# A change to a kernel

A Trainium2 kernel in raw Bass for eight cores. Each change is traced through the code before it is run; then its result is given, and at the end why.

## The inputs

From the reference program:

~~~python
D_MODEL = 1024
BATCH = 8
SEQ = 2048
DEPTH = 1
DEC_BATCH = 128
DEC_SEQ = 1
PAST_LEN = 16384
D_MIX = 2 * D_MODEL
SSD_WIDTH = (3 * D_MIX) // 4
SSD_HEAD_DIM = 64
SSD_HEADS = SSD_WIDTH // SSD_HEAD_DIM
SSD_GROUPS = 4
SSD_HEADS_PER_GROUP = SSD_HEADS // SSD_GROUPS
SSD_STATE = 64
SSD_CONV_W = 4
SSD_CHUNK = 128
CONV_DIM = SSD_WIDTH + 2 * SSD_GROUPS * SSD_STATE
POOL_WIDTH = D_MIX - SSD_WIDTH
POOL_WINDOWS = (2, 4, 8, 16)
POOL_GROUPS = len(POOL_WINDOWS)
POOL_GROUP_DIM = POOL_WIDTH // POOL_GROUPS
POOL_MAX = max(POOL_WINDOWS)
D_FF = 128 * ((8 * D_MODEL // 3 + 127) // 128)
FFN_CONV_W = 3
IN_COLS = SSD_WIDTH + CONV_DIM + SSD_HEADS + POOL_WIDTH
EPS = 1e-6
def setup_inputs(seed: int = 0) -> dict:
    key = jax.random.key(seed)
    ks = jax.random.split(key, 24)
    f32 = jnp.float32
    L = DEPTH
    def nrm(k, shape, scale):
        return jax.random.normal(k, shape, f32) * scale
    dt0 = jnp.exp(jax.random.uniform(ks[10], (L, SSD_HEADS), f32, math.log(1e-3), math.log(1e-1)))
    return {
        "x_prompt": nrm(ks[0], (BATCH, SEQ, D_MODEL), 1.0),
        "x_sample": nrm(ks[1], (DEC_BATCH, DEC_SEQ, D_MODEL), 1.0),
        "state_ssm": nrm(ks[2], (L, DEC_BATCH, SSD_HEADS, SSD_HEAD_DIM, SSD_STATE), 0.1),
        "state_conv": nrm(ks[3], (L, DEC_BATCH, SSD_CONV_W - 1, CONV_DIM), 1.0),
        "state_pool": nrm(ks[4], (L, DEC_BATCH, POOL_MAX - 1, POOL_WIDTH), 1.0),
        "state_ffn_conv": nrm(ks[5], (L, DEC_BATCH, FFN_CONV_W - 1, 2 * D_FF), 1.0),
        "norm1_w": 1.0 + nrm(ks[6], (L, D_MODEL), 0.02),
        "w_in": nrm(ks[7], (L, D_MODEL, IN_COLS), D_MODEL ** -0.5),
        "conv_w": nrm(ks[8], (L, SSD_CONV_W, CONV_DIM), SSD_CONV_W ** -0.5),
        "conv_b": nrm(ks[9], (L, CONV_DIM), 0.02),
        "dt_bias": dt0 + jnp.log(-jnp.expm1(-dt0)),
        "a_log": jnp.log(jax.random.uniform(ks[11], (L, SSD_HEADS), f32, 1.0, 16.0)),
        "d_skip": 1.0 + nrm(ks[12], (L, SSD_HEADS), 0.1),
        "ssd_norm_w": 1.0 + nrm(ks[13], (L, SSD_WIDTH), 0.02),
        "pool_w": nrm(ks[14], (L, POOL_GROUPS, POOL_GROUP_DIM, POOL_GROUP_DIM), POOL_GROUP_DIM ** -0.5),
        "pool_scale": 1.0 + nrm(ks[15], (L, POOL_WIDTH), 0.1),
        "w_out": nrm(ks[16], (L, D_MIX, D_MODEL), D_MIX ** -0.5),
        "norm2_w": 1.0 + nrm(ks[17], (L, D_MODEL), 0.02),
        "w_up": nrm(ks[18], (L, D_MODEL, 2 * D_FF), D_MODEL ** -0.5),
        "ffn_conv_w": nrm(ks[19], (L, FFN_CONV_W, 2 * D_FF), FFN_CONV_W ** -0.5),
        "ffn_conv_b": nrm(ks[20], (L, 2 * D_FF), 0.02),
        "w_down": nrm(ks[21], (L, D_FF, D_MODEL), D_FF ** -0.5),
        "final_norm_w": 1.0 + nrm(ks[22], (D_MODEL,), 0.02),
    }
~~~

## The kernel

This version passes the check below. Parts that the changes do not touch are left out, as marked.

~~~python
import contextlib
import numpy as np
import concourse.bass as bass
import concourse.mybir as mybir
from concourse.bass_utils import run_bass_kernel_spmd
F32 = mybir.dt.float32
BF16 = mybir.dt.bfloat16
AF = mybir.ActivationFunctionType
ALU = mybir.AluOpType
AX = mybir.AxisListType
NCORES = 8
D = 1024
SEQ = 2048
NS = 16
H = 24
P = 64
NST = 64
G = 4
SSDW = 1536
CONVD = 2048
POOLW = 512
DFF = 2816
INC = 4120
EPS = 1e-6
# ... lines 25 to 28 left out
NEGBIG = -30000.0
class Signal:
    def __init__(self, nc, stack, name, table, step=1):
        self.sem = stack.enter_context(nc.semaphore(name))
        self.table = table.setdefault(name, {})
        self.step = step
        self.count = 0
    def did(self, *event):
        self.count += self.step
        self.table[event] = self.count
        return self.sem, self.step
    def after(self, *event):
        return self.sem, self.table.get(event, 1)
    def total(self):
        return self.sem, max(self.table.values(), default=1)
def bc(ap, shape):
    return ap.to_broadcast(list(shape))
def build_pass(table):
    nc = bass.Bass("TRN2", target_bir_lowering=False)
    def dram(name, shape, kind, dt=F32):
        return nc.dram_tensor(name, list(shape), dt, kind=kind).ap()
    EI, EO = "ExternalInput", "ExternalOutput"
# ... lines 51 to 90 left out
    def signal(name, step=1):
        return Signal(nc, st, name, table, step)
    def sb(stack, name, shape, dt=F32):
        return stack.enter_context(nc.sbuf_tensor(name, list(shape), dt))
    ps = st.enter_context(nc.psum_tensor("ps", [128, 8, 512], F32))
    ident = sb(st, "ident", [128, 128])
    identb = sb(st, "identb", [128, 128], BF16)
    tri = sb(st, "tri", [128, 128])
    ones = sb(st, "ones", [128, 128])
    negtri = sb(st, "negtri", [128, 128], BF16)
    tri16 = sb(st, "tri16", [128, 128], BF16)
# ... lines 102 to 112 left out
    def cw(k, c):
        return vecA[:, 16 + k * 16 + c:17 + k * 16 + c]
    def cb(c):
        return vecA[:, 80 + c:81 + c]
    def fw(k, c):
        return vecB[:, k * 44 + c:k * 44 + c + 1]
    def fb(c):
        return vecB[:, 132 + c:133 + c]
# ... lines 121 to 156 left out
    ssd_mm = signal("ssd_mm")
    ssd_act = signal("ssd_act")
    ssd_dve = signal("ssd_dve")
    ssd_pool = signal("ssd_pool")
# ... lines 161 to 168 left out
    dt_act = signal("dt_act")
    dt_dve = signal("dt_dve")
# ... lines 171 to 209 left out
    WA = sb(ws, "WA", [128, 8 * INC + 16 * D], BF16)
# ... lines 211 to 250 left out
    PC = 16
    NIT = 3 * (P // PC)
# ... lines 253 to 259 left out
    with nc.Block() as block:
# ... lines 261 to 355 left out
            def rstd(col, n, rows, ev):
                e.activation(col, col, AF.Ln, scale=1.0 / n, bias=eps_t[0:rows, :]).then_inc(*smp_act.did(ev, "ln"))
                e.wait_ge(*smp_act.after(ev, "ln"))
                e.activation(col, col, AF.Exp, scale=-0.5).then_inc(*smp_act.did(ev, "rstd"))
# ... lines 360 to 413 left out
        def _(e):
            e.wait_ge(*const_made.after("tri"))
            e.tensor_copy(identb[:], ident[:]).then_inc(*const_dve.did("identb"))
            e.tensor_copy(tri16[:], tri[:]).then_inc(*const_dve.did("tri16"))
# ... lines 418 to 438 left out
            def bcw(k):
                return bc(cw3[:, k, :].unsqueeze(2), [128, 16, NS])
# ... lines 441 to 472 left out
            e.tensor_tensor(Tb[:, 0, :], B_r[:], C_r[:], ALU.mult).then_inc(*smp_dve.did("bc"))
            e.wait_ge(*smp_dve.after("bc"))
            e.tensor_reduce(cb_r[:], Tb[:, 0, :], AX.X, ALU.add).then_inc(*smp_dve.did("cb_r"))
            for i in range(NIT):
# ... lines 477 to 482 left out
            e.wait_ge(*smp_dve.after("state_y", NIT - 1))
            e.tensor_tensor(y_r[:], y_r[:], bc(dec_r[:].unsqueeze(2), [128, 3, P]), ALU.mult).then_inc(*smp_dve.did("y_dec"))
            e.wait_ge(*smp_dve.after("y_dec"))
            e.scalar_tensor_tensor(y_r[:].rearrange("p s d -> p (s d)"), dtx_r[:].rearrange("p s d -> p (s d)"),
                                   cb_r[:, 0:1], y_r[:].rearrange("p s d -> p (s d)"),
                                   ALU.mult, ALU.add).then_inc(*smp_dve.did("y_r"))
            e.tensor_tensor(dtx_s[:].rearrange("p (h d) -> p h d", h=H),
                            xbc_tok[:, 0:SSDW].rearrange("p (h d) -> p h d", h=H),
                            bc(D_bc[0:NS, :].unsqueeze(2), [NS, H, P]), ALU.mult).then_inc(*smp_dve.did("xD"))
            e.wait_ge(*y_tok_ld.after())
            e.wait_ge(*smp_dve.after("xD"))
# ... lines 494 to 497 left out
            e.tensor_tensor(ycatTs[:, 0:12, :], ps[:, 2, 0:12 * NS].rearrange("p (k t) -> p k t", k=12),
                            bc(ssdw.unsqueeze(2), [128, 12, NS]), ALU.mult).then_inc(*smp_dve.did("ycat"))
            e.wait_ge(*xs_in_ld.after("res"))
            for hh in range(2):
# ... lines 502 to 592 left out
    pst = contextlib.ExitStack()
    xin = sb(pst, "xin", [128, D])
    hnT = [sb(pst, f"hnT{i}", [128, 8, T1], BF16) for i in range(2)]
    Rst = [sb(pst, f"Rst{i}", [128, 3 + T1]) for i in range(4)]
    Acc = [sb(pst, f"Acc{i}", [128, T1]) for i in range(6)]
    xc = [sb(pst, f"xc{i}", [128, 4, T1], BF16) for i in range(2)]
    halo = sb(pst, "halo", [128, 16, 3])
    x_tok = [sb(pst, f"x_tok{i}", [128, 2, SSDW], BF16) for i in range(2)]
    BT16 = sb(pst, "BT16", [128, 2, T1], BF16)
    Cz = [sb(pst, f"Cz{i}", [128, 4, T1], BF16) for i in range(2)]
    Bz = [sb(pst, f"Bz{i}", [128, 2, 4, 128], BF16) for i in range(2)]
    V = sb(pst, "V", [128, 4, 15 + T1])
    SA = [sb(pst, f"SA{g}", [128, 15 + T1]) for g in range(2)]
    SB = [sb(pst, f"SB{g}", [128, 15 + T1]) for g in range(2)]
    mT16 = sb(pst, "mT16", [128, 4, T1], BF16)
    dt_tok = [sb(pst, f"dt_tok{i}", [128, 2 * H]) for i in range(2)]
    lndt = [sb(pst, f"lndt{i}", [128, 2 * H]) for i in range(2)]
    sm = [sb(pst, f"sm{i}", [128, 3, 2 * H]) for i in range(2)]
    nacum = [sb(pst, f"nacum{i}", [128, 2 * H]) for i in range(2)]
    dtA = sb(pst, "dtA", [128, 2 * H])
    dtA16 = [sb(pst, f"dtA16{i}", [128, 2, 2 * H], BF16) for i in range(2)]
    w2 = [sb(pst, f"w2{i}", [128, 2 * H]) for i in range(2)]
    cdecH = [sb(pst, f"cdecH{i}", [128, 2, 12]) for i in range(2)]
    xw = sb(pst, "xw", [128, SSDW], BF16)
    CBsb = sb(pst, "CBsb", [128, 4, 128], BF16)
    EM = [sb(pst, f"EM{i}", [128, 4, 128], BF16) for i in range(4)]
    zy = [sb(pst, f"zy{i}", [128, SSDW]) for i in range(2)]
    y1b = sb(pst, "y1b", [128, SSDW], BF16)
    ss = [sb(pst, f"ss{i}", [128, 5]) for i in range(2)]
    junkB = sb(pst, "junkB", [128, 384], BF16)
    Dmat = sb(pst, "Dmat", [128, H, 128], BF16)
    H32 = sb(pst, "H32", [128, 768])
    H16 = sb(pst, "H16", [128, 768], BF16)
    ycatS = sb(pst, "ycatS", [128, 12, 128], BF16)
    ycatP = sb(pst, "ycatP", [128, 4, T1], BF16)
    xres = sb(pst, "xres", [128, D])
    L = 15 + T1
    NCH = SEQ // 128
    SUMS = []
    WIN = []
    for g in range(4):
        cur, lo = V[:, g, :], 0
# ... lines 635 to 641 left out
    LASTSUM = [0, 2, 5, 9]
    GPOS = (0, 1, 2, 3, 4, 6, 8, 10, 11, 12)
    ZPOS = (5, 7, 9)
    SLOTS = range(-4, NCH + 1)
    def heads(v, n):
        return bc(v.unsqueeze(2), [128, n, P])
    def is_chunk(c):
        return 0 <= c < NCH
    def next_tile(c):
        t = c // 2 + 1
        return t if 0 <= t < NT1 else None
    def proj_place(c, pos):
        n = 13 * (c + 4) + pos
        m = n - 2
        while m >= 0:
            pc, pp = m // 13 - 4, m % 13
            if (pp in ZPOS and is_chunk(pc + 1)) or (pp in GPOS and next_tile(pc) is not None):
                return 4 + n % 2, (pc, pp)
            m -= 2
        return 4 + n % 2, None
    def y_bank(c, b):
        return (3 * c + b) % 2
    def wait(e, sig, *event):
        if event in sig.table:
            e.wait_ge(*sig.after(*event))
    with nc.Block() as block:
# ... lines 668 to 682 left out
        def gate_mm(e, c, b):
            if not is_chunk(c + 1):
                return
            t, j = (c + 1) // 2, (c + 1) % 2
            bank, held = proj_place(c, ZPOS[b])
            if held:
                wait(e, proj_free, *held)
            for kc in range(8):
                m = e.matmul(ps[:, bank, :], hnT[t % 2][:, kc, j * 128:(j + 1) * 128],
                             w_in_sb[:, kc, b * 512:(b + 1) * 512], start=kc == 0, stop=kc == 7)
            m.then_inc(*proj_mm.did(c, ZPOS[b]))
        def decay_mm(e, c, k):
            if not is_chunk(c):
                return
            t, j = c // 2, c % 2
            if k == 0:
                wait(e, dt_dve, t, "lo")
                wait(e, res_dve, c - 2, 1)
            elif k == 1:
                wait(e, res_dve, c - 2, 0)
            else:
                wait(e, ssd_act, c, "E", k - 2)
            for h in range(4 * k, 4 * k + 4):
                A = ps[:, 2 + k % 2, (h % 4) * 128:(h % 4 + 1) * 128]
                hj = j * H + h
                e.matmul(A, bc(dtA16[t % 2][:, 0, hj:hj + 1], [128, 128]), tri16[:], start=True, stop=False)
                e.matmul(A, bc(dtA16[t % 2][:, 1, hj:hj + 1], [128, 128]), tri16[:], start=False, stop=False)
                m = e.matmul(A, identb[:], negtri[:], start=False, stop=True)
            m.then_inc(*ssd_mm.did(c, "decay", k))
        def yoff_mm(e, c, b):
            if not is_chunk(c):
                return
            t, j = c // 2, c % 2
            if b == 0:
                wait(e, ssd_act, c - 1, "H16")
                wait(e, init_pool, "H16")
                wait(e, chan_act, t, 15, 1)
                if j == 0:
                    wait(e, dt_dve, t, "acum")
                else:
                    wait(e, win_act, t, 3)
            elif b == 1:
                wait(e, cb_act, c)
            else:
                wait(e, ssd_dve, c, "y1b", 0)
            col = b * 512
            while col < (b + 1) * 512:
                g = col // 384
                n = min((g + 1) * 384, (b + 1) * 512) - col
                src = (g // 2) * 384 + col - g * 384
                m = e.matmul(ps[:, 6 + b % 2, col - b * 512:col - b * 512 + n],
                             Cz[t % 2][:, g, j * 128:(j + 1) * 128], H16[:, src:src + n])
                col += n
            m.then_inc(*ssd_mm.did(c, "yoff", b))
        def yadd_mm(e, c, b):
            if not is_chunk(c):
                return
            n = 3 * c + b - 2
            wait(e, ssd_dve, c, "y1b", b)
            wait(e, y_dve, n // 3, "gated", n % 3)
            e.matmul(ps[:, y_bank(c, b), :], identb[:], y1b[:, b * 512:(b + 1) * 512], start=True, stop=False,
                     skip_group_check=True).then_inc(*ssd_mm.did(c, "yadd", b))
        def ydiag_mm(e, c, k):
            if not is_chunk(c):
# ... lines 747 to 751 left out
            if j == 0 and k == 0:
                wait(e, chan_act, t, "tok", 2)
            wait(e, ssd_dve, c, "M", k)
            for h in range(4 * k, 4 * k + 4):
                yo = ps[:, y_bank(c, b), h % 8 * 64:(h % 8 + 1) * 64]
                xh = x_tok[t % 2][:, j, h * 64:(h + 1) * 64]
                e.matmul(yo, EM[(6 * c + k) % 4][:, h % 4, :], xh, start=False, stop=False, skip_group_check=True)
                m = e.matmul(yo, Dmat[:, h, :], xh, start=False, stop=h % 8 == 7, skip_group_check=True)
            m.then_inc(*ssd_mm.did(c, "ydiag", k))
        def state_mm(e, c, jj):
            if not is_chunk(c):
                return
            t, j = c // 2, c % 2
            wait(e, ssd_dve, c, "y1b", 2 - jj)
            wait(e, chan_dve, t, "Bz")
            wait(e, ssd_pool, c, "xw")
            for a in range(2):
                g = 2 * jj + a
                m = e.matmul(ps[:, 6 + jj, 0:384], Bz[t % 2][:, j, g, :], xw[:, g * 384:(g + 1) * 384],
                             start=a == 0, stop=a == 1)
            m.then_inc(*ssd_mm.did(c, "state", jj))
        def y_transpose(e, c, b):
            if not is_chunk(c):
# ... lines 775 to 789 left out
        def out_proj(e, c, hh):
            if not is_chunk(c):
                return
            j = c % 2
            if hh == 0:
                wait(e, y_dve, c, "ycat", 2)
                wait(e, win_act, c // 2, 3)
            for kc in range(16):
                lhs = ycatS[:, kc, :] if kc < 12 else ycatP[:, kc - 12, j * 128:(j + 1) * 128]
                m = e.matmul(ps[:, 3 - hh, :], lhs, w_out_sb[:, kc, hh * 512:(hh + 1) * 512], start=kc == 0, stop=kc == 15)
            m.then_inc(*out_mm.did(c, hh))
        def hn_transpose(e, c, half):
# ... lines 802 to 804 left out
            if half == 0:
                wait(e, norm_act, c, "xn")
                wait(e, hn_dve, c - 1, 0)
                wait(e, ssd_dve, s, "state", 0)
                wait(e, chan_act, s // 2 + 1, "tok", 2 * (s % 2))
            else:
                wait(e, hn_dve, c - 1, 1)
                wait(e, ssd_dve, s, "state", 1)
            for i in range(4):
                kc = half * 4 + i
                m = e.transpose(ps[:, 6 + half, i * 128:(i + 1) * 128], xin[:, kc * 128:(kc + 1) * 128], ident[:])
            m.then_inc(*hn_tr.did(c, half))
        def chan_transpose(e, c, q):
# ... lines 818 to 821 left out
            if q % 2 == 0:
                wait(e, ssd_dve, c, "state", 0)
                wait(e, dt_dve, t, "bias") if q else wait(e, dt_dve, t - 1, "acum")
            else:
                wait(e, hn_dve, c + 4, 1)
# ... lines 827 to 832 left out
        def small_mm(e, c):
# ... lines 834 to 844 left out
            else:
                wait(e, chan_act, t, "tok", 2)
                wait(e, dt_dve, t, "dtA")
                e.matmul(ps[:, 6, 0:2 * H], tri[:], dtA[:])
                e.matmul(ps[:, 6, 2 * H:4 * H], ones[:], dtA[:]).then_inc(*dt_mm.did(t, "acum"))
        def pool_proj(e, c, half):
# ... lines 851 to 853 left out
            if half == 0:
                wait(e, win_dve, t)
                wait(e, chan_act, t + 1, "tok", 1)
                wait(e, hn_dve, c + 4, 1)
                wait(e, ssd_dve, c, "state", 1)
            else:
                wait(e, dt_dve, t + 1, "bias")
                wait(e, ssd_dve, c, "state", 0)
            for g in (2 * half, 2 * half + 1):
                m = e.matmul(ps[:, 7 - half, (g % 2) * T1:(g % 2 + 1) * T1], pw16[:, g, :], mT16[:, g, :])
            m.then_inc(*pool_mm.did(t, half))
        def cb_mm(e, c):
            if not is_chunk(c):
                return
            t, j = c // 2, c % 2
            wait(e, chan_act, t, 15, 1)
            wait(e, chan_act, t, 13)
            wait(e, win_act, t, 1) if j else wait(e, chan_dve, t, "Bz")
            wait(e, ssd_dve, c - 1, "state", 1)
            for g in range(4):
                m = e.matmul(ps[:, 7, g * 128:(g + 1) * 128], BT16[:, g // 2, j * 128:(j + 1) * 128],
                             Cz[t % 2][:, g, j * 128:(j + 1) * 128])
            m.then_inc(*cb_mmed.did(c))
        @block.tensor
        def _(e):
# ... lines 879 to 925 left out
            for q in range(4):
                if q < 2:
                    e.wait_ge(*ssd_dve.after(NCH - 1, "state", q))
                else:
                    e.wait_ge(*tail_act.after("conv", q - 2))
# ... lines 931 to 939 left out
            for q in range(6):
                e.wait_ge(*(ssd_dve.after(NCH - 1, "state", 1) if q < 2 else tail_act.after("state", q - 2)))
                e.wait_ge(*y_dve.after(NCH - 1, "gated", 2))
                e.transpose(ps[:, q % 2, 0:128], H32[:, q * 128:(q + 1) * 128], ident[:]).then_inc(*tail_pe.did("state", q))
        def exp_sums(e, c):
            if c % 2 or not is_chunk(c):
                return
            t = c // 2
            s = sm[t % 2][:].rearrange("p a h -> p (a h)")
            wait(e, dt_dve, t, "nacum")
            e.activation(s, s, AF.Exp).then_inc(*ssd_act.did(t, "sm"))
        def decay_exp(e, c, k):
            if not is_chunk(c):
                return
            t, j = c // 2, c % 2
            n = 6 * c + k - 4
            wait(e, ssd_mm, c, "decay", k)
            wait(e, ssd_mm, n // 6, "ydiag", n % 6)
            for h in range(4 * k, 4 * k + 4):
                hj = j * H + h
                m = e.activation(EM[(6 * c + k) % 4][:, h % 4, :], ps[:, 2 + k % 2, (h % 4) * 128:(h % 4 + 1) * 128],
                                 AF.Exp, bias=nacum[t % 2][:, hj:hj + 1], scale=1.0)
            m.then_inc(*ssd_act.did(c, "E", k))
        def group_tap(e, c, i):
            t = next_tile(c)
            if t is None:
                return
            gi, pos = 10 * (c % 2) + i, GPOS[i]
            bank, _held = proj_place(c, pos)
            wait(e, proj_mm, c, pos)
            if gi >= 16:
                wait(e, win_pool, t, "shift")
                wait(e, init_pool, "V")
                e.activation(V[:, gi - 16, 15:15 + T1], ps[:, bank, 0:T1], AF.Copy).then_inc(*proj_free.did(c, pos))
                return
            n = 16 * t + gi
            wait(e, conv_dve, n - 4, 2)
            wait(e, conv_pool, n - 4, "save")
            e.activation(Rst[n % 4][:, 3:3 + T1], ps[:, bank, 0:T1], AF.Copy).then_inc(*conv_act.did(n, "raw"))
            m = n - 6
            wait(e, chan_act, m // 16, m % 16, *((1,) if m % 16 >= 14 else ()))
            e.activation(Acc[n % 6][:], ps[:, bank, 0:T1], AF.Copy, scale=cw(3, gi)).then_inc(*proj_free.did(c, pos))
        def group_silu(e, c, i):
            t = next_tile(c)
# ... lines 984 to 988 left out
            if gi >= 14:
                wait(e, ssd_mm, 2 * t - 3, "yoff", 2)
                wait(e, cb_mmed, 2 * t - 3)
                wait(e, init_pool, "Cz")
                for a in range(2):
                    sl = slice(a * 64, (a + 1) * 64)
                    e.activation(Cz[t % 2][sl, 2 * (gi - 14) + a, :], Acc[n % 6][sl, :], AF.Silu,
                                 bias=cb(gi)[sl, :]).then_inc(*chan_act.did(t, gi, a))
                return
            if q == 3:
# ... lines 999 to 1001 left out
            else:
                m = 3 * t + q - 2
                wait(e, chan_tr, m // 3, m % 3)
                dst = xc[(3 * t + q) % 2][:, gi % 4, :]
            e.activation(dst, Acc[n % 6][:], AF.Silu, bias=cb(gi)).then_inc(*chan_act.did(t, gi))
        def chan_tok(e, c, q):
            t = next_tile(c)
            if t is None or q == 3:
                return
            wait(e, chan_tr, t, q)
            wait(e, ssd_mm, 2 * t - 3, "ydiag", 5)
            wait(e, ssd_pool, 2 * t - 3, "xw")
            e.activation(x_tok[t % 2][:, :, q * 512:(q + 1) * 512],
                         ps[:, 6 + q % 2, :].bitcast(BF16).rearrange("p (j x) -> p j x", j=2),
                         AF.Copy).then_inc(*chan_act.did(t, "tok", q))
        def hn_square(e, c):
            if not is_chunk(c):
                return
            e.wait_ge(*xin_ld.after(c))
            wait(e, norm_act, c - 1, "sq")
            wait(e, y_act, c - 5, "sq", 1)
            wait(e, y_act, c - 6, "yn")
            wait(e, y_dve, c - 6, "yn")
            wait(e, norm_act, c - 2, "xn")
            e.activation(junk[:], xin[:], AF.Square, scale=D ** -0.5, accum_out=ss[c % 2][:, 4:5]).then_inc(*norm_act.did(c, "sq"))
        def rstd(e, c):
            cols = slice(0 if is_chunk(c - 1) else 4, 5 if is_chunk(c + 4) else 4)
            if cols.start == cols.stop:
                return
            s = ss[c % 2][:, cols]
            wait(e, y_act, c - 1, "sq", 1)
            wait(e, y_dve, c - 1, "sq", 3)
            wait(e, norm_act, c + 4, "sq")
            e.activation(s, s, AF.Ln, bias=eps_t[:], scale=1.0).then_inc(*norm_act.did(c, "ln"))
            e.wait_ge(*norm_act.after(c, "ln"))
            e.activation(s, s, AF.Exp, scale=-0.5).then_inc(*norm_act.did(c, "rstd"))
        def hn_scale(e, c):
            if not is_chunk(c):
                return
            wait(e, norm_act, c - 4, "rstd")
            e.activation(xin[:], xin[:], AF.Copy, scale=ss[c % 2][:, 4:5]).then_inc(*norm_act.did(c, "xn"))
        def y_scale(e, c, g):
            if not is_chunk(c):
                return
            wait(e, norm_act, c + 1, "rstd")
            yg = zy[c % 2][:, g * 384:(g + 1) * 384]
            e.activation(yg, yg, AF.Copy, scale=ss[(c + 1) % 2][:, g:g + 1]).then_inc(*y_act.did(c, "yn"))
        def softplus(e, c):
            t = next_tile(c)
            if t is None or c % 2 == 0:
                return
            d = dt_tok[t % 2][:]
            wait(e, dt_dve, t, "bias")
            e.activation(d, d, AF.Exp).then_inc(*dt_act.did(t, "exp"))
            e.wait_ge(*dt_act.after(t, "exp"))
            e.activation(d, d, AF.Ln, bias=1.0, scale=1.0).then_inc(*dt_act.did(t, "dt"))
            e.wait_ge(*dt_act.after(t, "dt"))
            e.activation(lndt[t % 2][:], d, AF.Ln).then_inc(*dt_act.did(t, "ln"))
        def gate_silu(e, c, b):
            if not is_chunk(c + 1):
                return
            pos = ZPOS[b]
            wait(e, proj_mm, c, pos)
            wait(e, y_tr, c - 1, b)
            e.activation(zy[(c + 1) % 2][:, b * 512:(b + 1) * 512], ps[:, proj_place(c, pos)[0], :],
                         AF.Silu).then_inc(*proj_free.did(c, pos))
        def state_cast(e, c):
            if not is_chunk(c) or c == NCH - 1:
                return
            wait(e, ssd_dve, c, "state", 1)
            wait(e, ssd_mm, c, "yoff", 2)
            e.activation(H16[:], H32[:], AF.Copy).then_inc(*ssd_act.did(c, "H16"))
        def y_square(e, c, g):
            if not is_chunk(c):
                return
            wait(e, y_dve, c, "gated", g)
            wait(e, norm_act, c + 4, "sq") if g == 0 else wait(e, y_act, c, "sq", 0)
            e.activation(junk[:, 0:384], zy[c % 2][:, g * 384:(g + 1) * 384], AF.Square, scale=384 ** -0.5,
                         accum_out=ss[(c + 1) % 2][:, g:g + 1]).then_inc(*y_act.did(c, "sq", g))
        def pool_scale_out(e, c):
            if c % 2 or not is_chunk(c):
                return
            t = c // 2
            for g in range(4):
                wait(e, pool_mm, t, g // 2)
                wait(e, out_mm, c - 1, 1)
                e.activation(ycatP[:, g, :], ps[:, 7 - g // 2, (g % 2) * T1:(g % 2 + 1) * T1], AF.Copy,
                             scale=pscale[:, g:g + 1]).then_inc(*win_act.did(t, g))
        def cb_copy(e, c):
            if not is_chunk(c):
                return
            wait(e, cb_mmed, c)
            wait(e, ssd_dve, c - 1, "M", 5)
            e.activation(CBsb[:].rearrange("p g l -> p (g l)"), ps[:, 7, :], AF.Copy).then_inc(*cb_act.did(c))
        @block.scalar
# ... lines 1097 to 1143 left out
                if q:
                    e.wait_ge(*tail_st.after("conv", q - 1))
                e.activation(stage[0:3, 0:512], ps[0:3, 6 + q % 2, :], AF.Copy).then_inc(*tail_act.did("conv", q))
            e.wait_ge(*tail_pe.after("pool"))
            e.wait_ge(*tail_st.after("conv", 3))
            e.activation(stage[0:15, 0:512], ps[0:15, 6, :], AF.Copy).then_inc(*tail_act.did("pool"))
            e.wait_ge(*tail_st.after("pool"))
            for q in range(6):
                e.wait_ge(*tail_pe.after("state", q))
                e.activation(stage[:, q * 128:(q + 1) * 128], ps[:, q % 2, 0:128], AF.Copy).then_inc(*tail_act.did("state", q))
        def chunk_scales(e, c):
            if c % 2 or not is_chunk(c):
                return
            t = c // 2
            wait(e, ssd_act, t, "sm")
            wait(e, ssd_pool, c - 3, "xw")
            e.tensor_tensor(w2[t % 2][:], sm[t % 2][:, 1, :], dt_tok[t % 2][:], ALU.mult).then_inc(*ssd_dve.did(t, "w2"))
            wait(e, ssd_pool, c - 3, "decay")
            for a in range(2):
                src = sm[t % 2][a * 64:(a + 1) * 64, 2, :].rearrange("p (j jj x) -> p j jj x", j=2, jj=2)
                for j in range(2):
                    m = e.tensor_copy(cdecH[t % 2][a * 64:(a + 1) * 64, j, :].rearrange("p (jj r) -> p jj r", jj=2),
                                      src[:, j, :, 6 * a:6 * a + 6])
                    m.then_inc(*ssd_dve.did(t, "cdecH", a, j) if (a, j) != (1, 1) else ssd_dve.did(t, "cdecH"))
        def y_off(e, c, b):
            if not is_chunk(c):
                return
            t, j = c // 2, c % 2
            wait(e, ssd_mm, c, "yoff", b)
            wait(e, ssd_act, t, "sm")
            wait(e, ssd_mm, c - 1, "yadd", b)
            e.tensor_tensor(y1b[:, b * 512:(b + 1) * 512].rearrange("p (h d) -> p h d", d=P),
                            ps[:, 6 + b % 2, :].rearrange("p (h d) -> p h d", d=P),
                            heads(sm[t % 2][:, 0, j * H + 8 * b:j * H + 8 * b + 8], 8),
                            ALU.mult).then_inc(*ssd_dve.did(c, "y1b", b))
        def mix(e, c, k):
            if not is_chunk(c):
# ... lines 1181 to 1183 left out
            M = EM[(6 * c + k) % 4]
            lo = 4 * k
            while lo < 4 * k + 4:
# ... lines 1187 to 1189 left out
                m = e.tensor_tensor(Mg, Mg, bc(CBsb[:, g, :].unsqueeze(1), [128, hi - lo, 128]), ALU.mult)
                m.then_inc(*ssd_dve.did(c, "M", k) if hi == 4 * k + 4 else ssd_dve.did(c, "M", k, "part"))
                lo = hi
        def conv(e, c, i):
# ... lines 1194 to 1205 left out
        def gated(e, c, b):
            if not is_chunk(c):
                return
            blk = zy[c % 2][:, b * 512:(b + 1) * 512]
            wait(e, ssd_mm, c, "ydiag", 2 * b + 1)
            wait(e, proj_free, c - 1, ZPOS[b])
            e.tensor_tensor(blk, ps[:, y_bank(c, b), :], blk, ALU.mult).then_inc(*y_dve.did(c, "gated", b))
        def y_square2(e, c, g):
            if not is_chunk(c):
                return
            wait(e, y_dve, c, "gated", 2)
            wait(e, y_dve, c - 1, "sq", 3) if g == 2 else wait(e, y_dve, c, "sq", 2)
            yg = zy[c % 2][:, g * 384:(g + 1) * 384]
            e.scalar_tensor_tensor(junkB[:], yg, 1.0 / 384, yg, ALU.mult, ALU.mult,
                                   accum_out=ss[(c + 1) % 2][:, g:g + 1]).then_inc(*y_dve.did(c, "sq", g))
        def y_scale2(e, c):
            if not is_chunk(c):
                return
            wait(e, norm_act, c + 1, "rstd")
            for g in (0, 2, 3):
                yg = zy[c % 2][:, g * 384:(g + 1) * 384]
                m = e.tensor_scalar(yg, yg, ss[(c + 1) % 2][:, g:g + 1], None, ALU.mult)
                m.then_inc(*y_dve.did(c, "yn") if g == 3 else y_dve.did(c, "yn", g))
        def y_evict(e, c, b):
            if not is_chunk(c):
                return
            wait(e, y_tr, c, b)
            wait(e, out_mm, c - 1, 1)
            e.tensor_tensor(ycatS[:, b * 4:b * 4 + 4, :], ps[:, 2 + b % 2, :].rearrange("p (k t) -> p k t", k=4),
                            bc(ssdw[:, b * 4:b * 4 + 4].unsqueeze(2), [128, 4, 128]),
                            ALU.mult).then_inc(*y_dve.did(c, "ycat", b))
        def state_add(e, c, jj):
            if not is_chunk(c):
                return
            wait(e, ssd_mm, c, "state", jj)
            wait(e, ssd_pool, c, "decay")
            e.tensor_tensor(H32[:, jj * 384:(jj + 1) * 384], ps[:, 6 + jj, 0:384], H32[:, jj * 384:(jj + 1) * 384],
                            ALU.add).then_inc(*ssd_dve.did(c, "state", jj))
        def residual(e, c, hh):
            if not is_chunk(c):
                return
            e.wait_ge(*xres_ld.after(c))
            wait(e, out_mm, c, hh)
            e.tensor_tensor(xres[:, hh * 512:(hh + 1) * 512], ps[:, 3 - hh, :], xres[:, hh * 512:(hh + 1) * 512],
                            ALU.add).then_inc(*res_dve.did(c, hh))
        def hn_evict(e, c, half):
            if not is_chunk(c):
                return
            t, j = c // 2, c % 2
            wait(e, hn_tr, c, half)
            wait(e, proj_mm, c - 5, 12)
            wait(e, proj_mm, c - 5, 9)
            e.tensor_tensor(hnT[t % 2][:, half * 4:half * 4 + 4, j * 128:(j + 1) * 128],
                            ps[:, 6 + half, :].rearrange("p (k t) -> p k t", k=4),
                            bc(n1w[:, half * 4:half * 4 + 4].unsqueeze(2), [128, 4, 128]),
                            ALU.mult).then_inc(*hn_dve.did(c, half))
        def b_evict(e, c):
            t = next_tile(c)
            if t is None or c % 2 == 0:
                return
            wait(e, chan_tr, t, 3)
            wait(e, ssd_mm, 2 * t - 3, "state", 1)
            wait(e, init_pool, "Bz")
            src = ps[:, 7, :].bitcast(BF16).rearrange("p (j x) -> p j x", j=2)
            for q in range(4):
                i, a = q // 2, q % 2
                m = e.tensor_copy(Bz[t % 2][:, :, q, a * 64:(a + 1) * 64], src[:, :, i * 128 + a * 64:i * 128 + (a + 1) * 64])
                m.then_inc(*chan_dve.did(t, "Bz") if q == 3 else chan_dve.did(t, "Bz", q))
        def dt_bias_add(e, c):
            t = next_tile(c)
            if t is None or c % 2:
                return
            wait(e, dt_mm, t, "dt")
            wait(e, ssd_dve, t - 2, "w2")
            e.tensor_tensor(dt_tok[t % 2][:].rearrange("p (j h) -> p j h", j=2),
                            ps[:, 6, 0:2 * H].rearrange("p (j h) -> p j h", j=2),
                            bc(dtb_bc[:].unsqueeze(1), [128, 2, H]), ALU.add).then_inc(*dt_dve.did(t, "bias"))
        def dt_split(e, c):
            t = next_tile(c)
            if t is None or c % 2 == 0:
                return
            d16 = dtA16[t % 2]
            wait(e, dt_act, t, "ln")
            wait(e, dt_mm, t - 1, "acum")
            e.tensor_tensor(dtA[:].rearrange("p (j h) -> p j h", j=2), dt_tok[t % 2][:].rearrange("p (j h) -> p j h", j=2),
                            bc(a_bc[:].unsqueeze(1), [128, 2, H]), ALU.mult).then_inc(*dt_dve.did(t, "dtA"))
            e.wait_ge(*dt_dve.after(t, "dtA"))
            wait(e, ssd_mm, 2 * t - 3, "decay", 5)
            e.tensor_copy(d16[:, 0, :], dtA[:]).then_inc(*dt_dve.did(t, "hi"))
            e.wait_ge(*dt_dve.after(t, "hi"))
            e.tensor_tensor(d16[:, 1, :], dtA[:], d16[:, 0, :], ALU.subtract).then_inc(*dt_dve.did(t, "lo"))
        def dt_sums(e, c):
            t = next_tile(c)
            if t is None or c % 2 == 0:
                return
            s = sm[t % 2]
            wait(e, dt_mm, t, "acum")
            wait(e, ssd_dve, t - 2, "cdecH")
            wait(e, ssd_dve, 2 * t - 3, "y1b", 2)
            e.tensor_copy(s[:, 0::2, :], ps[:, 6, 0:4 * H].rearrange("p (a h) -> p a h", a=2)).then_inc(*dt_dve.did(t, "acum"))
            e.wait_ge(*dt_dve.after(t, "acum"))
            wait(e, ssd_act, 2 * t - 3, "E", 5)
            e.tensor_tensor(s[:, 1, :], s[:, 2, :], s[:, 0, :], ALU.subtract).then_inc(*dt_dve.did(t, "dend"))
            e.tensor_tensor(nacum[t % 2][:], lndt[t % 2][:], s[:, 0, :], ALU.subtract).then_inc(*dt_dve.did(t, "nacum"))
        def window_mean(e, c, g):
            if c % 2 or not is_chunk(c):
                return
            t = c // 2
            wait(e, win_pool, t, "sum", LASTSUM[g])
            wait(e, pool_mm, t - 1, 1)
            m = e.scalar_tensor_tensor(mT16[:, g, :], WIN[g][:, 15:L], 1.0 / (2 << g), V[:, g, 15:L], ALU.mult, ALU.subtract)
            if t == 0:
                n = (2 << g) - 1
                m.then_inc(*win_dve.did(g, "all"))
                if g:
                    e.wait_ge(*win_dve.after(t, g - 1, "m"))
                e.tensor_tensor(edge[:, 0:n], WIN[g][:, 15:15 + n], invc[:, 0:n], ALU.mult).then_inc(*win_dve.did(g, "mean"))
                e.wait_ge(*win_dve.after(g, "mean"))
                m = e.tensor_tensor(mT16[:, g, 0:n], edge[:, 0:n], V[:, g, 15:15 + n], ALU.subtract)
            m.then_inc(*win_dve.did(t) if g == 3 else win_dve.did(t, g, "m"))
# ... lines 1326 to 1374 left out
        def history_load(e, n):
            if not 0 <= n < 16 * NT1:
                return
            wait(e, conv_dve, n - 4, 2)
            wait(e, conv_pool, n - 4, "save")
            wait(e, conv_pool, n - 16, "save")
            wait(e, init_pool, "halo")
            e.tensor_copy(Rst[n % 4][:, 0:3], halo[:, n % 16, :]).then_inc(*conv_pool.did(n, "load"))
        def history_save(e, n):
            wait(e, conv_act, n, "raw")
            e.wait_ge(*conv_pool.after(n, "load"))
            e.tensor_copy(halo[:, n % 16, :], Rst[n % 4][:, T1:T1 + 3]).then_inc(*conv_pool.did(n, "save"))
        def weigh_x(e, c):
            if not is_chunk(c):
                return
            t, j = c // 2, c % 2
            wait(e, ssd_dve, t, "w2")
            wait(e, chan_act, t, "tok", 2)
            wait(e, ssd_mm, c - 1, "state", 1)
            e.tensor_tensor(xw[:].rearrange("p (h d) -> p h d", h=H), x_tok[t % 2][:, j, :].rearrange("p (h d) -> p h d", h=H),
                            heads(w2[t % 2][:, j * H:(j + 1) * H], H), ALU.mult).then_inc(*ssd_pool.did(c, "xw"))
        def decay_state(e, c):
            if not is_chunk(c):
                return
            t, j = c // 2, c % 2
            wait(e, ssd_dve, t, "cdecH")
            wait(e, ssd_dve, c - 1, "state", 1)
            wait(e, ssd_act, c - 1, "H16")
            wait(e, init_pool, "H32")
            Hv = H32[:].rearrange("p (h d) -> p h d", d=P)
            e.tensor_tensor(Hv, Hv, heads(cdecH[t % 2][:, j, :], 12), ALU.mult).then_inc(*ssd_pool.did(c, "decay"))
        def window_sum(e, c, n):
            if c % 2 or not is_chunk(c):
                return
            t = c // 2
            g, step, lo, src, dst = SUMS[n]
# ... lines 1411 to 1417 left out
            else:
                wait(e, win_pool, t, "shift")
            e.tensor_tensor(dst[:, lo:L], src[:, lo:L], src[:, lo - step:L - step], ALU.add).then_inc(*win_pool.did(t, "sum", n))
        def window_shift(e, c):
            t = next_tile(c)
            if c % 2 == 0 or t is None or t == 0:
                return
            wait(e, win_dve, t - 1)
            wait(e, win_pool, t - 1, "sum", 9)
            e.tensor_copy(V[:, :, 0:15], V[:, :, T1:T1 + 15]).then_inc(*win_pool.did(t, "shift"))
# ... lines 1428 to 1495 left out
    R = sb(fst, "R", [128, 4, 2 + T2])
    A = sb(fst, "A", [128, 6, T2])
# ... lines 1498 to 1506 left out
    SW = 22 * NS
# ... lines 1508 to 1512 left out
    UPB = []
    for g4 in range(6):
        lo, hi = 4 * g4, min(22, 4 * g4 + 4)
        UPB += [(lo, hi), (22 + lo, 22 + hi)]
    up_block = {cc: b for b, (lo, hi) in enumerate(UPB) for cc in range(lo, hi)}
    LAST = NT2 - 1
    SJ = 4
    def norm_blocks(t):
        return [(j, 128) for j in range(4)] + ([(SJ, NS)] if t == LAST else [])
    def Rt(half, fc):
        return R[:, 2 * half + fc % 2, :]
    def At(half, fc):
        return A[:, 3 * half + fc % 3, :]
    def dn_bank(j):
        return 6 if j % 2 == 0 else 4
    def c3(v):
        return v.rearrange("p (c b) -> p c b", c=22)
    with nc.Block() as block:
        def load_rows(e, t, j):
            n = 128 if j < SJ else NS
            if j >= 2:
                e.wait_ge(*f_hn_tr.after(t, j - 2, 1))
            elif t:
                e.wait_ge(*f_hn_tr.after(t - 1, j + 2, 1))
            r0 = t * T2 + j * 128
            e.dma_start(out=xb[0:n, j % 2, :], in_=x2s[r0:r0 + n, :]).then_inc(*xb_ld[j % 2].did(t, j))
        def load_residual(e, t, j):
            n = 128 if j < SJ else NS
            if j >= 2:
                e.wait_ge(*y_st[j % 2].after(t, j - 2))
            elif t == LAST:
                e.wait_ge(*stf_tr.after(10))
            elif t:
                e.wait_ge(*y_st[j].after(t - 1, j + 2))
            r0 = t * T2 + j * 128
            e.dma_start(out=xr[0:n, j % 2, :], in_=x2s[r0:r0 + n, :]).then_inc(*xr_ld[j % 2].did(t, j))
        def store_rows(e, t, j):
            n = 128 if j < SJ else NS
            r0 = t * T2 + j * 128
            e.wait_ge(*dn_dve.after(t, j, "y"))
            e.dma_start(out=y_p[r0:r0 + n, :] if j < SJ else y_s, in_=xr[0:n, j % 2, :]).then_inc(*y_st[j % 2].did(t, j))
        def halves(v):
            return v.rearrange("p (a b) -> p a b", a=2)
# ... lines 1556 to 1568 left out
        def final_rstd(e, t, j):
            n = 128 if j < SJ else NS
            sq = ssq2[0:n, 5 + j % 2:6 + j % 2]
            e.wait_ge(*dn_dve.after(t, j, "add", 1))
            if t == LAST and j == 0:
                e.wait_ge(*up_pool.after(t, 21, 1, "save"))
            e.activation(junk2[0:n], halves(xr[0:n, j % 2, :]), AF.Square, accum_out=sq).then_inc(*dn_act.did(t, j, "sq"))
            e.wait_ge(*dn_act.after(t, j, "sq"))
            e.activation(sq, sq, AF.Ln, scale=1.0 / D, bias=eps_t[0:n, :]).then_inc(*dn_act.did(t, j, "ln"))
            e.wait_ge(*dn_act.after(t, j, "ln"))
            e.activation(sq, sq, AF.Exp, scale=-0.5).then_inc(*dn_act.did(t, j, "rstd"))
        def gate_silu(e, t, fc):
            e.wait_ge(*up_dve.after(t, fc, 0, 1))
            e.activation(At(0, fc), At(0, fc), AF.Silu).then_inc(*up_act.did(t, fc, "silu"))
        def gate_mult(e, t, fc):
            e.wait_ge(*up_act.after(t, fc, "silu"))
            e.wait_ge(*up_dve.after(t, fc, 1, 1))
            e.tensor_tensor(actT[:, fc, :], At(0, fc), At(1, fc), ALU.mult).then_inc(*up_dve.did(t, fc, "act"))
        def tap(e, t, fc, half, k):
            cc = 22 * half + fc
            if k == 0:
                e.wait_ge(*up_act.after(t, fc, half, "tap"))
                e.wait_ge(*up_pool.after(t, fc, half, "load"))
            else:
                e.wait_ge(*up_dve.after(t, fc, half, 0))
            e.scalar_tensor_tensor(At(half, fc), Rt(half, fc)[:, k:k + T2], fw(k, cc), At(half, fc),
                                   ALU.mult, ALU.add).then_inc(*up_dve.did(t, fc, half, k))
        def hn_evict2(e, t, j, n):
            dst = hn2T[:, :, j * 128:j * 128 + n] if j < SJ else hnS[:]
            for half in range(2):
                e.wait_ge(*f_hn_tr.after(t, j, half))
                e.tensor_tensor(dst[:, half * 4:half * 4 + 4, :],
                                ps[:, 2 * (j % 2) + half, 0:4 * n].rearrange("p (k t) -> p k t", k=4),
                                bc(n2w[:, half * 4:half * 4 + 4].unsqueeze(2), [128, 4, n]),
                                ALU.mult).then_inc(*f_hn_dve.did(t, j, half))
        def residual_rows(e, t, j):
            n = 128 if j < SJ else NS
            e.wait_ge(*xr_ld[j % 2].after(t, j))
            for hh in range(2):
                e.wait_ge(*dn_mm.after(t, j, hh))
                e.tensor_tensor(xr[0:n, j % 2, hh * 512:(hh + 1) * 512], ps[0:n, dn_bank(j) + hh, :],
                                xr[0:n, j % 2, hh * 512:(hh + 1) * 512], ALU.add).then_inc(*dn_dve.did(t, j, "add", hh))
        def final_rows(e, t, j):
            n = 128 if j < SJ else NS
            e.wait_ge(*dn_act.after(t, j, "rstd"))
            e.wait_ge(*fnw_in.after())
            e.scalar_tensor_tensor(xr[0:n, j % 2, :], xr[0:n, j % 2, :], ssq2[0:n, 5 + j % 2:6 + j % 2], fnw_bc[0:n, :],
                                   ALU.mult, ALU.mult).then_inc(*dn_dve.did(t, j, "y"))
        def hn_transpose2(e, t, j, n):
            e.wait_ge(*f_norm_act.after(t, j, "xn"))
            for half in range(2):
                b = 2 * (j % 2) + half
                if j >= 2:
                    e.wait_ge(*f_hn_dve.after(t, j - 2, half))
                elif t:
                    e.wait_ge(*up_act.after(t - 1, 20 + half, j, "tap"))
                for q in range(4):
                    kc = half * 4 + q
                    tr = e.transpose(ps[:, b, q * n:(q + 1) * n], xb[0:n, j % 2, kc * 128:(kc + 1) * 128], ident[0:n, 0:n])
                tr.then_inc(*f_hn_tr.did(t, j, half))
# ... lines 1629 to 1787 left out
                def wb(k):
                    return bc(vecB[:, k * 44 + half * 22:k * 44 + half * 22 + 22].unsqueeze(2), [128, 22, NS])
# ... lines 1790 to 1793 left out
                e.tensor_tensor(acc, acc, wb(3), ALU.add).then_inc(*smp_up_dve.did(half, "bias"))
# ... lines 1795 to 1864 left out
def build_nc():
    table = {}
    build_pass(table)
    return build_pass(table)
_NC_CACHE = {}
def kernel(x_prompt, x_sample, state_ssm, state_conv, state_pool, state_ffn_conv,
# ... lines 1871 to 1910 left out
    R = res.results
# ... lines 1912 to 1926 left out
~~~

## The check

Each version is built for the chip and then run in the instruction-level simulator with its race detector on. The run must end, and the outputs must be finite and agree with the reference within bounds. A version can fail by a data race, a semaphore race, a deadlock, NaN or inf, wrong values, a read of memory that it has not written, or a refusal by the build. The simulator fills memory that was never written with NaN and refuses most reads of bytes that still belong to an earlier tile.

## Change 1, to the kernel above

~~~diff
--- before.py
+++ after.py
@@ -606,12 +606,13 @@
     SB = [sb(pst, f"SB{g}", [128, 15 + T1]) for g in range(2)]
     mT16 = sb(pst, "mT16", [128, 4, T1], BF16)
     dt_tok = [sb(pst, f"dt_tok{i}", [128, 2 * H]) for i in range(2)]
-    lndt = [sb(pst, f"lndt{i}", [128, 2 * H]) for i in range(2)]
+    lndt = sb(pst, "lndt", [128, 2 * H])
     sm = [sb(pst, f"sm{i}", [128, 3, 2 * H]) for i in range(2)]
-    nacum = [sb(pst, f"nacum{i}", [128, 2 * H]) for i in range(2)]
+    nacum = sb(pst, "nacum", [128, 2 * H])
+    nac16 = [sb(pst, f"nac16{i}", [128, 3, 2 * H], BF16) for i in range(2)]
     dtA = sb(pst, "dtA", [128, 2 * H])
     dtA16 = [sb(pst, f"dtA16{i}", [128, 2, 2 * H], BF16) for i in range(2)]
-    w2 = [sb(pst, f"w2{i}", [128, 2 * H]) for i in range(2)]
+    w2 = sb(pst, "w2", [128, 2 * H])
     cdecH = [sb(pst, f"cdecH{i}", [128, 2, 12]) for i in range(2)]
     xw = sb(pst, "xw", [128, SSDW], BF16)
     CBsb = sb(pst, "CBsb", [128, 4, 128], BF16)
@@ -696,7 +697,7 @@
                 return
             t, j = c // 2, c % 2
             if k == 0:
-                wait(e, dt_dve, t, "lo")
+                wait(e, dt_dve, t, "nacum")
                 wait(e, res_dve, c - 2, 1)
             elif k == 1:
                 wait(e, res_dve, c - 2, 0)
@@ -705,10 +706,15 @@
             for h in range(4 * k, 4 * k + 4):
                 A = ps[:, 2 + k % 2, (h % 4) * 128:(h % 4 + 1) * 128]
                 hj = j * H + h
-                e.matmul(A, bc(dtA16[t % 2][:, 0, hj:hj + 1], [128, 128]), tri16[:], start=True, stop=False)
-                e.matmul(A, bc(dtA16[t % 2][:, 1, hj:hj + 1], [128, 128]), tri16[:], start=False, stop=False)
-                m = e.matmul(A, identb[:], negtri[:], start=False, stop=True)
-            m.then_inc(*ssd_mm.did(c, "decay", k))
+                e.matmul(A, bc(dtA16[t % 2][:, 0, hj:hj + 1], [128, 128]), tri16[:], start=True, stop=False, skip_group_check=True)
+                e.matmul(A, bc(dtA16[t % 2][:, 1, hj:hj + 1], [128, 128]), tri16[:], start=False, stop=False,
+                         skip_group_check=True)
+            A4 = ps[:, 2 + k % 2, :].rearrange("p (h l) -> p h l", h=4)
+            for part in range(3):
+                row = nac16[t % 2][:, part, j * H + 4 * k:j * H + 4 * k + 4]
+                e.matmul(A4, identb[:], bc(row.unsqueeze(2), [128, 4, 128]), start=False, stop=False, skip_group_check=True)
+            e.matmul(A4, identb[:], bc(negtri[:].unsqueeze(1), [128, 4, 128]), start=False, stop=True,
+                     skip_group_check=True).then_inc(*ssd_mm.did(c, "decay", k))
         def yoff_mm(e, c, b):
             if not is_chunk(c):
                 return
@@ -955,10 +961,7 @@
             n = 6 * c + k - 4
             wait(e, ssd_mm, c, "decay", k)
             wait(e, ssd_mm, n // 6, "ydiag", n % 6)
-            for h in range(4 * k, 4 * k + 4):
-                hj = j * H + h
-                m = e.activation(EM[(6 * c + k) % 4][:, h % 4, :], ps[:, 2 + k % 2, (h % 4) * 128:(h % 4 + 1) * 128],
-                                 AF.Exp, bias=nacum[t % 2][:, hj:hj + 1], scale=1.0)
+            m = e.activation(EM[(6 * c + k) % 4][:], ps[:, 2 + k % 2, :].rearrange("p (h l) -> p h l", h=4), AF.Exp)
             m.then_inc(*ssd_act.did(c, "E", k))
         def group_tap(e, c, i):
             t = next_tile(c)
@@ -1056,7 +1059,8 @@
             e.wait_ge(*dt_act.after(t, "exp"))
             e.activation(d, d, AF.Ln, bias=1.0, scale=1.0).then_inc(*dt_act.did(t, "dt"))
             e.wait_ge(*dt_act.after(t, "dt"))
-            e.activation(lndt[t % 2][:], d, AF.Ln).then_inc(*dt_act.did(t, "ln"))
+            wait(e, dt_dve, t - 1, "rest", 0)
+            e.activation(lndt[:], d, AF.Ln).then_inc(*dt_act.did(t, "ln"))
         def gate_silu(e, c, b):
             if not is_chunk(c + 1):
                 return
@@ -1156,8 +1160,8 @@
                 return
             t = c // 2
             wait(e, ssd_act, t, "sm")
-            wait(e, ssd_pool, c - 3, "xw")
-            e.tensor_tensor(w2[t % 2][:], sm[t % 2][:, 1, :], dt_tok[t % 2][:], ALU.mult).then_inc(*ssd_dve.did(t, "w2"))
+            wait(e, ssd_pool, c - 1, "xw")
+            e.tensor_tensor(w2[:], sm[t % 2][:, 1, :], dt_tok[t % 2][:], ALU.mult).then_inc(*ssd_dve.did(t, "w2"))
             wait(e, ssd_pool, c - 3, "decay")
             for a in range(2):
                 src = sm[t % 2][a * 64:(a + 1) * 64, 2, :].rearrange("p (j jj x) -> p j jj x", j=2, jj=2)
@@ -1306,7 +1310,15 @@
             e.wait_ge(*dt_dve.after(t, "acum"))
             wait(e, ssd_act, 2 * t - 3, "E", 5)
             e.tensor_tensor(s[:, 1, :], s[:, 2, :], s[:, 0, :], ALU.subtract).then_inc(*dt_dve.did(t, "dend"))
-            e.tensor_tensor(nacum[t % 2][:], lndt[t % 2][:], s[:, 0, :], ALU.subtract).then_inc(*dt_dve.did(t, "nacum"))
+            r, n16 = nacum, nac16[t % 2]
+            wait(e, ssd_mm, 2 * t - 3, "decay", 5)
+            e.tensor_tensor(r[:], lndt[:], s[:, 0, :], ALU.subtract).then_inc(*dt_dve.did(t, "rest", 0))
+            for part in range(3):
+                e.wait_ge(*dt_dve.after(t, "rest", part))
+                e.tensor_copy(n16[:, part, :], r[:]).then_inc(*dt_dve.did(*((t, "part", part) if part < 2 else (t, "nacum"))))
+                if part < 2:
+                    e.wait_ge(*dt_dve.after(t, "part", part))
+                    e.tensor_tensor(r[:], r[:], n16[:, part, :], ALU.subtract).then_inc(*dt_dve.did(t, "rest", part + 1))
         def window_mean(e, c, g):
             if c % 2 or not is_chunk(c):
                 return
@@ -1392,7 +1404,7 @@
             wait(e, chan_act, t, "tok", 2)
             wait(e, ssd_mm, c - 1, "state", 1)
             e.tensor_tensor(xw[:].rearrange("p (h d) -> p h d", h=H), x_tok[t % 2][:, j, :].rearrange("p (h d) -> p h d", h=H),
-                            heads(w2[t % 2][:, j * H:(j + 1) * H], H), ALU.mult).then_inc(*ssd_pool.did(c, "xw"))
+                            heads(w2[:, j * H:(j + 1) * H], H), ALU.mult).then_inc(*ssd_pool.did(c, "xw"))
         def decay_state(e, c):
             if not is_chunk(c):
                 return
~~~

### Trace

**Step 1. The hunks.**
- Buffers: `lndt`, `nacum`, `w2` drop from two copies to one; `nac16` is new, two copies of [128, 3, 48] in BF16.
- `decay_mm`: the k == 0 wait moves from `"lo"` to `"nacum"`. Per-head matmuls keep hi and lo. Three matmuls with `nac16` and one with `negtri` now cover all of bank 2 + k % 2.
- `decay_exp`: one activation over four heads, with no bias.
- `softplus`: a wait on `(t - 1, "rest", 0)` before `lndt` is written.
- `chunk_scales`: single `w2`; the wait moves from xw(c-3) to xw(c-1).
- `dt_sums`: `nacum` becomes a remainder split into three BF16 parts, with events `rest` and `part`; the last part signals `"nacum"`.
- `weigh_x`: reads the single `w2`.

**Step 2. Space and names.** The three lost copies free 3 × 192 = 576 bytes per partition. `nac16` adds 2 × 3 × 48 × 2 = 576. The net is zero. The printed uses of `lndt[t % 2]`, `nacum[t % 2]` and `w2[t % 2]` are all rewritten.

**Step 3. Is the single `w2` overwritten while Pool reads it?** It is written at even c = 2t and read by `weigh_x` at 2t and 2t+1. For t = 0 no event exists and none is needed. For t = 1 the DVE waits for xw(1), the last reader of tile 0; for t = 7 it waits for xw(13). xw(1) itself needs w2 of tile 0, tok 2 and state(0, 1), all of an earlier chunk. `wait(e, ssd_pool, c - 1, "xw")` orders the overwrite, and `weigh_x` still waits for `(t, "w2")`.

**Step 4. Is the single `lndt` safe?** ACT writes it for t after `rest 0` of t-1, its only reader. At t = 0 the event is absent and nothing was read before. The new read in `dt_sums` follows dt_mm `acum`, which waits for `dtA`, which the DVE issues after `wait(e, dt_act, t, "ln")`. The write precedes the read through that chain.

**Step 5. The split itself.** For one t, the order on `dt_dve` within `dt_sums` is acum, dend, rest 0, part 0, rest 1, part 1, rest 2, nacum. Part 0 waits for rest 0, and rest 1 waits for part 0 before it subtracts in place; part 1, rest 2 and the final copy repeat this. Every read-after-write on the DVE therefore has a semaphore wait. Rewriting `nacum` at t+1 comes after the wait for that t's `acum`, whose count on the same semaphore is beyond nacum(t). `nac16[t % 2]` was last read by the decay matmuls of chunk 2(t-2)+1 = 2t-3, and `wait(e, ssd_mm, 2 * t - 3, "decay", 5)` covers that. Three BF16 parts hold about 24 bits, so precision is kept.

**Step 6. Does the moved wait block PE?** decay(2t, 0) now waits for nacum(t), made in slot 2t-1 by `dt_sums` after `small_mm`'s acum matmul. decay(2t, 2) already waited for E(2t, 0). If ACT issues `exp_sums` first, as its bias use suggests, that already needed nacum(t). Of the decay matmuls, only k = 0 and 1 wait earlier than before. The PE body that places `small_mm` against `decay_mm` is left out, so a cycle here is neither shown nor excluded. It is left as a residual doubt.

**Step 7. Operand forms.** `A4` is [128, 4, 128] over one 2 KiB bank, 512 FP32 columns. The moving operand `bc(row.unsqueeze(2), [128, 4, 128])` is SBUF BF16 with 512 columns, and a zero step is a read only. With `identb` stationary, output [s, h, l] = part[s, h], the per-partition bias that the activation used to add. The activation reads 512 columns of one bank and writes BF16 to SBUF. These forms are within the limits.

**Step 8. Do the bank-wide matmuls add to the per-head sums?** The quoted lines are

`e.matmul(A, bc(dtA16[t % 2][:, 0, hj:hj + 1], [128, 128]), tri16[:], start=True, stop=False, skip_group_check=True)`

and afterwards `e.matmul(A4, identb[:], ..., start=False, ...)`. The case c = 0, k = 0 uses bank 2:
- h = 0: start clears the bits; columns 0-127 receive hi and their bits are set. lo adds.
- h = 1: start again. The Trainium skill's page on PSUM states that the first matmul of a group clears the has-written bits over the whole 2 KiB bank in the quadrants written, not over its own columns alone. All four quadrants are written, so the bits of columns 0-127 are cleared while their data stay. Columns 128-255 get hi plus lo, with bits set.
- h = 2: clears 0-255's bits and sets 256-383.
- h = 3: clears those and sets 384-511.

Entering the `A4` loop, only columns 384-511 have their bits set. Part 0 with start=False adds in 384-511 and overwrites columns 0-383, since their bits are clear. The cumulative sums of heads 0, 1 and 2 are gone. Parts 1 and 2 and `negtri` then add onto part 0.

The old code was immune: each head's mask matmul was issued before the next head's start, so no group stayed open across a clear. `skip_group_check=True` removes a check on such groups and changes no bit. `ydiag_mm` shows the safe form: one bank-wide start in `yadd_mm`, then only start=False. The same happens for k = 1 in bank 3, and for every k up to 5 and every chunk to 15, because each head uses start=True.

**Step 9. What do heads 0-2 of each four then hold?** The intended exponent is acum[l] - acum[s] + ln dt[s] plus the mask, at most about ln dt for kept s ≤ l. Without acum[l] it is ln dt[s] - acum[s]. acum is a running sum of dt × a with a negative, so -acum[s] grows along the chunk. The mask value -30000 still removes the other triangle, but late s at l ≥ s stays, for example s = l = 127.

Magnitude: -a lies in 1 to 16, and dt is the softplus of a projection of roughly unit spread plus `dt_bias`, whose own softplus is dt0 in 0.001 to 0.1; the projection raises the mean to perhaps 1.6 times dt0. For a = 12 and dt0 = 0.06, 128 × 12 × 0.06 × 1.6 ≈ 147, above the FP32 exponential limit near 88. A product dt0 × a above about 0.43 suffices. Among 18 affected heads one or more such heads is likely. Exp then gives inf in `EM`; `mix` multiplies it by `CBsb`, and the sums in `ydiag_mm` hold inf or NaN, which flows through gating and the norm to `y_p`. If no head were that large, the values would still be wrong by many orders.

**Step 10. Remaining places.** Folding the bias into PSUM removes ACT's direct read of `nacum`. The E(k) event still releases the bank and `EM`, and `"ydiag"` of n still guards the slot. Neither place gives an earlier certain fault.

**Step 11. Weighing.** The buffer merges close by their waits. The unseen PE order leaves a small chance of a hang. The lost sums in step 8 occur on every schedule, from the first chunk. Their first visible effect should be overflow in the exponential, with finite but wrong values as the alternative. The forecast is inf or NaN.

Verdict before the run: it produces NaN or inf (chance of passing: 12 in 100).

### Result

The version produced NaN or inf.

~~~text
NonfiniteError: dt.float32@ps_set+1024:[[4096, 128], [1, 512]]_acted has 378 nonfinite elements, 0.5767822265625%
~~~

## Trying a fix

Step 8 found this fault and step 9 its overflow. The message's `ps_set+1024` with 512 columns is bank 2, read by `decay_exp`; 378 of 65,536 elements are nonfinite. The repair must leave one start per bank; starting with the bank-wide part 0 follows `yadd_mm`.

~~~diff
--- before.py
+++ after.py
@@ -704,14 +704,14 @@
             else:
                 wait(e, ssd_act, c, "E", k - 2)
+            A4 = ps[:, 2 + k % 2, :].rearrange("p (h l) -> p h l", h=4)
+            for part in range(3):
+                row = nac16[t % 2][:, part, j * H + 4 * k:j * H + 4 * k + 4]
+                e.matmul(A4, identb[:], bc(row.unsqueeze(2), [128, 4, 128]), start=part == 0, stop=False, skip_group_check=True)
             for h in range(4 * k, 4 * k + 4):
                 A = ps[:, 2 + k % 2, (h % 4) * 128:(h % 4 + 1) * 128]
                 hj = j * H + h
-                e.matmul(A, bc(dtA16[t % 2][:, 0, hj:hj + 1], [128, 128]), tri16[:], start=True, stop=False, skip_group_check=True)
+                e.matmul(A, bc(dtA16[t % 2][:, 0, hj:hj + 1], [128, 128]), tri16[:], start=False, stop=False, skip_group_check=True)
                 e.matmul(A, bc(dtA16[t % 2][:, 1, hj:hj + 1], [128, 128]), tri16[:], start=False, stop=False,
                          skip_group_check=True)
-            A4 = ps[:, 2 + k % 2, :].rearrange("p (h l) -> p h l", h=4)
-            for part in range(3):
-                row = nac16[t % 2][:, part, j * H + 4 * k:j * H + 4 * k + 4]
-                e.matmul(A4, identb[:], bc(row.unsqueeze(2), [128, 4, 128]), start=False, stop=False, skip_group_check=True)
             e.matmul(A4, identb[:], bc(negtri[:].unsqueeze(1), [128, 4, 128]), start=False, stop=True,
                      skip_group_check=True).then_inc(*ssd_mm.did(c, "decay", k))
~~~

Part 0 now clears and sets the bits of all 512 columns, so parts 1 and 2, every head's hi and lo, and `negtri` only add. The semaphore count, the waits and the space stay as they were; only the order of FP32 additions changes, with small rounding. The remaining risk is a fault hidden by the early stop, such as a race in the merged buffers or a deadlock from the unprinted PE order. The run reached the activation, and the printed waits close the merges. Chance of passing: 88 in 100.

The patched version passed the check.

The run confirms that one bank-wide start, on part 0, cures the lost sums in the simulator; the patched version was not run on a chip. It adds no wait and gives up nothing of the change: the three-part split, the bias-free activation and the single buffers stay. "The repair must leave one start per bank" is too strong: finishing each head's whole sum before the next start also works. No other printed place shows the slip.

## Why change 1 failed

The rule is the Trainium skill's on PSUM: a matmul that opens a group clears the has-written bits of its whole 2 KiB bank in the quadrants it writes, and keeps the data. What protected `decay_mm` before the change was that each head's sum was finished, mask included, before the next start.

A chip would be harmed: the skill page measures this clearing on trn2, with wrong numbers and no error (not run).

The trace in hindsight. The forecast was right, and by the right cause. Step 8 decided it: "only columns 384-511 have their bits set". Step 9 carried it to overflow, and the message names an activation that reads bank 2. Steps 8 and 9 hold. Step 6 rested on the left-out PE order and on a guess about `exp_sums`; the patched version keeps the `"nacum"` wait and passes, so that doubt of a hang closes in the simulator. The same pass supports the single `w2`, `lndt` and `nacum` of steps 3 to 5, which the patch leaves alone.

To carry over. When matmuls over a whole PSUM bank are appended to per-column groups in it, replay the has-written bits: every start in that bank and quadrant clears the earlier groups' bits, so only the first matmul there may start, unless each group is finished before the next start.
